# A change to a kernel

A Trainium2 kernel in raw Bass for eight cores. Each change is traced through the code before it is run; then its result is given, and at the end why.

## The inputs

From the reference program:

~~~python
D_MODEL = 1024
BATCH = 8
SEQ = 4096
DEPTH = 1
EPS = 1e-6
D_FF = 2816
CONV_CH = D_MODEL
CONV_WIDTH = 31
HEAD_DIM = 64
N_Q_HEADS = 16
N_KV_HEADS = 4
GROUP = N_Q_HEADS // N_KV_HEADS
WINDOW = 128
BLOCK = WINDOW
N_BUCKETS = 32
MAX_DISTANCE = 128
Q_W = N_Q_HEADS * HEAD_DIM
KV_W = N_KV_HEADS * HEAD_DIM
SPLITS = (2 * CONV_CH, Q_W, KV_W, KV_W, D_MODEL, D_MODEL)
IN_W = sum(SPLITS)
kernel_name = "hybrid_conformer_conv_swa_sink_macaron"
def setup_inputs(seed: int = 0) -> dict:
    key = jax.random.key(seed)
    ks = jax.random.split(key, 24)
    f32 = jnp.float32
    def w(k, shape, fan_in):
        return jax.random.normal(k, shape, f32) * (fan_in ** -0.5)
    def gain(k, n):
        return jnp.ones((n,), f32) + 0.01 * jax.random.normal(k, (n,), f32)
    return {
        "x": jax.random.normal(ks[0], (BATCH, SEQ, D_MODEL), f32),
        "ffn1_norm": gain(ks[1], D_MODEL),
        "ffn1_w_in": w(ks[2], (D_MODEL, 2 * D_FF), D_MODEL),
        "ffn1_w_out": w(ks[3], (D_FF, D_MODEL), D_FF),
        "mix_norm": gain(ks[4], D_MODEL),
        "w_in": w(ks[5], (D_MODEL, IN_W), D_MODEL),
        "conv_dw_kernel": w(ks[6], (CONV_WIDTH, CONV_CH), CONV_WIDTH),
        "conv_dw_bias": 0.01 * jax.random.normal(ks[7], (CONV_CH,), f32),
        "conv_ln_g": gain(ks[8], CONV_CH),
        "conv_ln_b": 0.01 * jax.random.normal(ks[9], (CONV_CH,), f32),
        "conv_w_proj": w(ks[10], (CONV_CH, D_MODEL), CONV_CH),
        "q_norm": gain(ks[11], HEAD_DIM),
        "k_norm": gain(ks[12], HEAD_DIM),
        "attn_sinks": jax.random.normal(ks[13], (N_Q_HEADS,), f32),
        "rel_bias": 0.1 * jax.random.normal(ks[14], (N_BUCKETS, N_Q_HEADS), f32),
        "attn_w_o": w(ks[15], (Q_W, D_MODEL), Q_W),
        "w_out": w(ks[16], (D_MODEL, D_MODEL), D_MODEL),
        "ffn2_norm": gain(ks[17], D_MODEL),
        "ffn2_w_in": w(ks[18], (D_MODEL, 2 * D_FF), D_MODEL),
        "ffn2_w_out": w(ks[19], (D_FF, D_MODEL), D_FF),
    }
~~~

## The kernel

This version passes the check below. Parts that the changes do not touch are left out, as marked.

~~~python
import math
from contextlib import ExitStack
import numpy as np
import concourse.bass as bass
import concourse.mybir as mybir
from concourse.bass_utils import run_bass_kernel_spmd
F32 = mybir.dt.float32
BF16 = mybir.dt.bfloat16
AF = mybir.ActivationFunctionType
ALU = mybir.AluOpType
S = 4096
D = 1024
DFF = 2816
FC = DFF // 128
KC = D // 128
EPS = 1e-6
CW = 31
T = 512
NT = S // T
QS = [(0, 6), (6, 12), (12, 17), (17, 22)]
NSLOT = 11
GRAN = 64
KB = 1024
ENGS = ["pe", "act", "dve", "pool", "sp"]
DMA_GBPS = 0.25e6
DMA_BOTH = 0.16e6
MARGIN = {"sp": 0.5, "pool": 2.0}
TABLE = {AF.Silu: "silu", AF.Tanh: "silu", AF.Exp: "nl", AF.Ln: "nl"}
class View:
    def __init__(self, get, toks, pt=None):
        self.get = get
        self.toks = toks
        self.pt = pt
    @property
    def ap(self):
        return self.get()
class Buf:
    def __init__(self, nc, name, off, shape, dtype):
        self.size = 4 if dtype == F32 else 2
        self.shape = tuple(shape)
        self.off = off
        self.t = nc.alloc_sbuf_tensor_at(name, [128] + list(shape), dtype, offset=off)
        self.idx = np.arange(int(np.prod(shape))).reshape(self.shape)
        self.cache = {}
    def v(self, *ix, p=None, f=None):
        key = str(ix)
        if key not in self.cache:
            el = self.idx[ix].ravel() * self.size + self.off
            self.cache[key] = [int(g) for g in np.unique(el // GRAN)]
        ap = self.t[(slice(None) if p is None else p,) + ix]
        if f:
            ap = f(ap)
        return View(lambda: ap, self.cache[key])
class Tile:
    def __init__(self, n, keep):
        self.n, self.keep = n, keep
        self.banks = None
        self.left = 0
        self.end = 0.0
        self.ops = []
class Op:
    __slots__ = ("eng", "fn", "deps", "cost", "table", "dma", "nbytes", "start", "end", "pos", "val", "raw", "i", "pts", "tag", "gate", "tr", "cast")
class Prog:
    def __init__(self):
        self.ops = []
        self.last_w = {}
        self.readers = {}
        self.last_dma = {}
    def add(self, eng, fn, reads, writes, cost, table=None, dma=None, nbytes=0, after=(), tag=""):
        o = Op()
        o.i = len(self.ops)
        o.eng, o.fn, o.cost, o.table, o.dma, o.nbytes, o.tag = eng, fn, cost, table, dma, nbytes, tag
# ... lines 73 to 110 left out
    def schedule(self):
# ... lines 112 to 124 left out
        bank = [(0.0, b, None) for b in range(8)]
# ... lines 126 to 129 left out
        INF = 1e18
# ... lines 131 to 165 left out
        def begin(e, i):
# ... lines 167 to 171 left out
            elif o.cast:
                for d in trs[-8:]:
                    t = max(t, d.end + 0.2)
                for j in due:
                    if j < i and wait["sp"][j] <= t:
                        return INF
            return t
        while done < len(ops):
            best = None
            due = [i for i in wait["sp"] if ops[i].tr]
            for e in ENGS:
                if not wait[e]:
                    continue
                if e == "pe":
# ... lines 186 to 190 left out
            if best is None:
                held = {}
                for o in ops:
                    for p in o.pts:
                        if p.banks is not None and p.left and left[o.i]:
                            held[p.name] = (o.i, o.tag, o.eng, [(ops[d].i, ops[d].tag, ops[d].eng) for d in o.deps if d in set(x.i for x in ops) and left[d] or d in wait[ops[d].eng]])
                raise ValueError(held, [(e, [(i, ops[i].tag, ops[i].eng) for i in sorted(wait[e])[:4]], len(bank)) for e in ENGS if wait[e]])
            t, e = best
            if e == "pe":
# ... lines 200 to 247 left out
            for p in o.pts:
# ... lines 249 to 251 left out
                if p.left == 0:
                    for b in p.banks:
                        bank.append((p.end, b, p))
                    bank.sort(key=lambda x: x[:2])
            o.pos = len(order[e])
            order[e].append(o)
            done += 1
            placed[pick] = True
            for s in succ[pick]:
                lat = 0.0 if (ops[s].eng == e and o.dma is None) else 0.2
                if ops[s].dma is not None:
                    lat += MARGIN[ops[s].eng]
                ready[s] = max(ready[s], o.end + lat)
                left[s] -= 1
                if not left[s]:
                    wait[ops[s].eng][s] = ready[s]
        self.order = order
        self.span = max(o.end for o in ops)
    def waits(self):
# ... lines 271 to 276 left out
        for o in seq:
            k = known[o.eng]
            need = []
            for d in o.deps:
                p = self.ops[d]
                if p.dma is None and o.dma is None and p.eng == o.eng and (o.eng == "pe" or d not in o.raw):
                    continue
                need.append(p)
            need.sort(key=lambda p: -p.end)
            w = {}
            for p in need:
# ... lines 288 to 291 left out
                for a, b in snap[p.i].items():
                    if k.get(a, 0) < b:
                        k[a] = b
            if o.dma is not None:
                dcnt[o.dma] = dcnt.get(o.dma, 0) + 16
                o.val = (o.dma, dcnt[o.dma])
# ... lines 298 to 302 left out
            snap[o.i] = s
            out[o.eng].append((list(w.items()), o))
        return out
def build():
    nc = bass.Bass("TRN2", target_bir_lowering=False, dynamic_dma_scratch_size=8192)
    es = ExitStack()
    P = Prog()
    def din(name, shape, dtype=F32):
        return nc.dram_tensor(name, shape, dtype, kind="ExternalInput").ap()
    def scr(name, shape, dtype):
        return nc.dram_tensor(name, shape, dtype).ap()
    x_d = din("x", [S, D])
    w1u_d = din("w1u", [FC, 128, 2048])
    w1d_d = din("w1d", [FC, 128, D])
    w2u_d = din("w2u", [FC, 128, 2048])
    w2d_d = din("w2d", [FC, 128, D])
    wb_d = din("wb", [16, 128, 2048])
    wq_d = din("wq", [6, 128, 2048])
    wm_d = din("wm", [8, 128, 2048])
    wo_d = din("wo", [4, 128, 2048])
    kk_d = din("kk", [8, 128, 768])
    cmask_d = din("cmask", [128, 8])
    eb_d = din("eb", [128, 4096])
    g1_d = din("g1", [D])
    g2_d = din("g2", [D])
    g3_d = din("g3", [D])
    lng_d = din("lng", [D])
    lnb_d = din("lnb", [D])
    cb_d = din("cb", [D])
    qkg_d = din("qkg", [128, 2])
    snk_d = din("snk", [128, 8])
    eye_d = din("eye", [128, 128])
    out_d = nc.dram_tensor("out", [S, D], F32, kind="ExternalOutput").ap()
    x1_d = scr("x1", [S, D], F32)
    x2_d = scr("x2", [S, D], F32)
    xn2_d = scr("xn2", [S, D], BF16)
    xn3_d = scr("xn3", [S, D], BF16)
    z_d = scr("z_s", [8, 128, 16, 256], BF16)
    cact_d = scr("cact_s", [S, D], BF16)
    sig_d = scr("sig_s", [NT, 16, 128, 512], F32)
    base = (nc.sbuf_base + 63) // 64 * 64
    top = [0]
    def buf(name, kb, shape, dtype):
        off = base + int(kb * KB)
        n = int(np.prod(shape)) * (4 if dtype == F32 else 2)
        assert off % 64 == 0 and off + n <= nc.sbuf_usable_end, (name, off + n)
        return Buf(nc, name, off, shape, dtype)
    gA = buf("gA", 0, [D], F32)
# ... lines 351 to 353 left out
    hid = [buf("hid%d" % i, [104, 110, 198][i], [6, T], BF16) for i in range(3)]
    wup = [buf("wup%d" % i, 116 + 6 * i, [KC, 256], BF16) for i in range(NSLOT)]
    wdn = [buf("wdn%d" % i, 120 + 6 * i, [D], BF16) for i in range(NSLOT)]
    hidX = buf("hidX", 176, [6, T], BF16)
    ident = buf("ident", 170, [128], BF16)
    xnA = [buf("xnA%d" % i, 182 + 2 * i, [D], BF16) for i in range(4)]
    tfA = [buf("tfA%d" % i, 190 + 2 * i, [T], F32) for i in range(4)]
    junkA = buf("junkA", 204, [D], BF16)
    lnb = buf("lnb_t", 4, [D], F32)
    lng = buf("lng_t", 190, [D], F32)
    y = buf("y", 8, [16, D], F32)
    hB = [buf("hB%d" % i, [206, 72, 80, 88, 96][i], [KC, T], BF16) for i in range(5)]
    cbias = buf("cbias", 104, [D], F32)
    so = [buf("so%d" % i, [108, 110, 172, 174, 176, 178][i], [D], BF16) for i in range(6)]
    wG = [buf("wG%d" % i, 116 + 4 * i, [KC, 256], BF16) for i in range(4)]
    wS = [buf("wS%d" % i, 132 + 4 * i, [KC, 256], BF16) for i in range(3)]
    zfm = [buf("zfm%d" % i, 144 + 4 * i, [16, 128], BF16) for i in range(2)]
    zsh = [buf("zsh%d" % i, 152 + 4.0625 * i, [16, 130], BF16) for i in range(4)]
    kk = [buf("kk%d" % i, 168.5 + 1.5 * i, [16 * 48], BF16) for i in range(2)]
    toep = [buf("toep%d" % i, 172 + 3 * i, [4, 3, 128], BF16) for i in range(3)]
    tfB = [buf("tfB%d" % i, [0, 2, 182, 184, 186, 188][i], [T], F32) for i in range(6)]
    EB = [buf("EB%d" % i, [194, 198, 202, 112][i], [D], F32) for i in range(4)]
    hMs = [buf("hM%d" % i, [88, 64][i], [KC, T], BF16) for i in range(2)]
    qns = [buf("qn%d" % i, [96, 206][i], [KC, T], BF16) for i in range(2)]
    kn = buf("kn", 72, [2, 8, 128], BF16)
    vb = buf("vb", 76, [8, 256], BF16)
    ob = [buf("o%d" % i, [80, 152][i], [KC, T], BF16) for i in range(2)]
    wQ = [buf("wQ%d" % i, [116, 120, 124, 128, 144, 148][i], [KC, 256], BF16) for i in range(6)]
    sq = [buf("sq%d" % i, 160 + i, [T], BF16) for i in range(3)]
    rs = [buf("rs%d" % i, 163 + 2 * i, [T], F32) for i in range(3)]
    et = [buf("et%d" % i, 169 + 2 * i, [2, T], BF16) for i in range(2)]
    pt = [buf("pt%d" % i, 173 + 2 * i, [2, T], BF16) for i in range(4)]
    tfM = [buf("tfM%d" % i, 182 + 2 * i, [T], F32) for i in range(4)]
    sg = [buf("sg%d" % i, 132 + 2 * i, [T], F32) for i in range(6)]
    xnM = [buf("xnM%d" % i, 104 + 2 * i, [D], BF16) for i in range(2)]
    gC = buf("gC", 190, [D], F32)
    xM = [buf("xM%d" % i, [0, 4, 108, 8, 12][i], [D], F32) for i in range(5)]
    wM = [buf("wM%d" % i, 8 + 4 * i, [KC, 256], BF16) for i in range(8)]
    wO = [buf("wO%d" % i, 40 + 4 * i, [2, D], BF16) for i in range(4)]
    cact = buf("cact", 56, [KC, T], BF16)
    mg = buf("mg", 64, [KC, T], BF16)
    sm = 214
    bones = buf("bones", sm, [128], BF16)
    ones = buf("ones", sm + 0.25, [64], BF16)
    mh = buf("mh", sm + 0.375, [8], F32)
    qkg = buf("qkg_t", sm + 0.4375, [2], F32)
    snk = buf("snk_t", sm + 0.5, [8], F32)
    ssb = [buf("ss%d" % i, sm + 0.5625 + 0.0625 * i, [4], F32) for i in range(4)]
    msb = [buf("ms%d" % i, sm + 0.8125 + 0.0625 * i, [4], F32) for i in range(4)]
    rsb = [buf("rstd%d" % i, sm + 1.0625 + 0.0625 * i, [4], F32) for i in range(4)]
    cmask = buf("cmask_t", sm + 1.3125, [8], BF16)
    bst = [buf("bst%d" % i, sm + 1.375 + 0.0625 * i, [12], F32) for i in range(4)]
    bmv = [buf("bmv%d" % i, sm + 1.625 + 0.0625 * i, [4, 2], F32) for i in range(2)]
    brs = [buf("brs%d" % i, sm + 1.75 + 0.0625 * i, [4], F32) for i in range(2)]
    ps = es.enter_context(nc.psum_tensor("ps", [128, 8, 512], F32))
    npt = [0]
    def bank(n=1, keep=0):
        npt[0] += 1
        p = Tile(n, keep)
        p.name = ("ps", npt[0])
        return p
    def PS(p, j=0, f=None):
        def get():
            a = ps[:, p.banks[j], :]
            return f(a) if f else a
        return View(get, [p.name], p)
    class Ring:
        def __init__(self, items):
            self.items, self.n = items, 0
        def next(self):
            r = self.items[self.n % len(self.items)]
            self.n += 1
            return r
    def mm(outs, mms, ins, cost, tag="", after=()):
        def fn(e):
            inst = None
            for (o, l, r, st, sp) in mms():
                inst = e.matmul(o, l, r, start=st, stop=sp)
            return inst
        return P.add("pe", fn, ins, outs, cost, tag=tag, after=after)
    def mm8(p, lhs, rhs, ins, k=KC, cols=512, tag="", after=()):
        return mm([PS(p)], lambda: [(ps[:, p.banks[0], 0:cols], lhs(i), rhs(i), i == 0, i == k - 1) for i in range(k)], ins,
                  k * (cols / 2400.0 + 0.0025), tag, after)
    def act(out, in_, func, n, bias=0.0, scale=1.0, accum=None, tag=""):
        ins = [in_]
        if isinstance(bias, View):
            ins.append(bias)
        outs = [out]
        if accum is not None:
            outs.append(accum)
        def fn(e):
            kw = dict(out=out.ap, in_=in_.ap, func=func, bias=bias.ap if isinstance(bias, View) else bias, scale=scale)
            if accum is not None:
                kw["accum_out"] = accum.ap
            return e.activation(**kw)
        return P.add("act", fn, ins, outs, max(0.29, 0.10 + n / 1200.0) + (0.08 if accum is not None else 0.0),
                     table=TABLE.get(func), tag=tag)
    def dve(fn, ins, outs, n, fixed=0.07, tag=""):
        return P.add("dve", fn, ins, outs, max(0.26, fixed + n / 960.0), tag=tag)
    def pool(fn, ins, outs, cost, tag=""):
        return P.add("pool", fn, ins, outs, cost, tag=tag)
    def dma(q, key, out, in_, ins, outs, nbytes, transpose=False, after=(), tag=""):
        if transpose:
            fn = lambda e: e.dma_start_transpose(out=out, in_=in_)
            cost = 4.8 * nbytes / (T * D * 2)
        else:
            fn = lambda e: e.dma_start(out=out, in_=in_)
            cost = 0.42 if q == "sp" else 0.7
        o = P.add(q, fn, ins, outs, cost, dma=key, nbytes=nbytes, after=after, tag=tag)
        o.tr = transpose
        o.cast = q == "pool" and nbytes >= 1 << 18
        return o
    def bcast_row(key, dst, src, after=()):
        dma("sp", key, dst.v().ap, src.partition_broadcast(128), [], [dst.v()], 128 * D * 4, after=after)
    dma("pool", "c5", ident.v().ap, eye_d, [], [ident.v()], 128 * 128 * 4)
    pool(lambda e: e.memset(mh.t[:], -0.5), [], [mh.v()], 0.2)
    def small_consts(after):
        dma("sp", "c2", qkg.v().ap, qkg_d, [], [qkg.v()], 1024, after=after)
        dma("sp", "c3", snk.v().ap, snk_d, [], [snk.v()], 4096, after=after)
        dma("pool", "c6", cmask.v().ap, cmask_d, [], [cmask.v()], 128 * 32, after=after)
        pool(lambda e: e.memset(ones.t[:], 1.0), [], [ones.v()], 0.2)
        pool(lambda e: e.memset(bones.t[:], 0.0), [], [bones.v()], 0.2)
        P.add("dve", lambda e: e.memset(bones.t[0:64, 0:64], 1.0), [], [bones.v()], 0.2)
        P.add("dve", lambda e: e.memset(bones.t[64:128, 64:128], 1.0), [], [bones.v()], 0.2)
        dve(lambda e: e.tensor_scalar_mul(out=qkg.t[:, 1:2], in0=qkg.t[:, 1:2], scalar1=8.0), [qkg.v()], [qkg.v()], 2)
# ... lines 479 to 482 left out
        s_, m_, r_ = ssb[k // 4], msb[k // 4], rsb[k // 4]
        c = slice(k % 4, k % 4 + 1)
        act(junk.v(), xblk.v(), AF.Square, D, accum=s_.v(c))
# ... lines 486 to 496 left out
    def load_tr(key, dst, src, row0, rtok, after=(), tag=""):
        return dma("sp", key, dst.v().ap, src[row0:row0 + T, :], rtok, [dst.v()], T * D * 2, transpose=True, after=after, tag=tag)
    def ffn(tag, wu_d, wd_d, x_src, x_tok, x_dst, dst_tok, first_norm, xn_src, xn_dst):
# ... lines 500 to 506 left out
        def load_x(s, i, after=()):
            got = []
            for tb in range(4):
                r0 = (4 * s + i) * T + tb * 128
                b = xb[4 * i + tb]
                got.append(dma("sp", "x%d" % (4 * i + tb), b.v().ap, x_src[r0:r0 + 128, :], [(x_tok, r0 // 128)], [b.v()], 128 * D * 4,
                               after=after, tag="x load"))
                if first_norm and (s, i, tb) == (0, 0, 0):
                    bcast_row("c0", gA, g1_d)
            return got
        def make_h(s, i):
            if first_norm:
                for tb in range(4):
                    xn = xnAr.next()
                    norm_block(xb[4 * i + tb], gA, xn, junkA, True)
                    hv = hs[i].v(slice(None), slice(128 * tb, 128 * tb + 128))
                    dma("sp", "t%d" % ((4 * i + tb) % 4), hv.ap, xn.t[:], [xn.v()], [hv], 128 * D * 2, transpose=True)
            else:
                r0 = (4 * s + i) * T
                load_tr("hA%d" % i, hs[i], xn_src, r0, [("xn3", r0 // 128 + tb) for tb in range(4)])
# ... lines 527 to 541 left out
        def slot(f):
            slot_of[f] = slots[cnt[0] % NSLOT]
            cnt[0] += 1
        def load_up(f, after=()):
            sl = slot_of[f]
            return dma("pool", "wu%d" % sl, wup[sl].v().ap, wu_d[f].rearrange("p (k n) -> p k n", n=256), [], [wup[sl].v()],
                       128 * 2048 * 4, after=after)
        def load_dn(f, after=()):
            sl = slot_of[f]
            return dma("pool", "wd%d" % sl, wdn[sl].v().ap, wd_d[f], [], [wdn[sl].v()], 128 * D * 4, after=after)
        def load_w(f, after=()):
            slot(f)
            load_up(f, after)
            load_dn(f, after)
        last = [None]
        def up(i, f0, f1, hd, base=0, keep=0):
            for f in range(f0, f1):
                sl = slot_of[f]
                ba, bb = bank(keep=keep), bank(keep=keep)
                for b, c0 in ((ba, 0), (bb, 128)):
                    last[0] = mm8(b, lambda kc, sl=sl, c0=c0: wup[sl].t[:, kc, c0:c0 + 128], lambda kc, i=i: hs[i].t[:, kc, :],
                                  [wup[sl].v(), hs[i].v()], tag="up")
                tf = tfAr.next()
                act(tf.v(), PS(ba), AF.Silu, T)
                hv = hd.v(f - f0 + base)
                dve(lambda e, v=PS(bb), tf=tf, hv=hv: e.tensor_tensor(out=hv.ap, in0=v.ap, in1=tf.t[:], op=ALU.mult),
                    [PS(bb), tf.v()], [hv], T)
# ... lines 569 to 581 left out
        def finish(s, i):
            for tb in range(4):
                r0 = (4 * s + i) * T + tb * 128
                xt = xb[4 * i + tb]
                dma("sp", "x%d" % (4 * i + tb), x_dst[r0:r0 + 128, :], xt.t[:], [xt.v()], [(dst_tok, r0 // 128)], 128 * D * 4)
                if xn_dst is not None:
                    k = xnAr.n % 4
                    xn = xnAr.next()
                    norm_block(xt, gB, xn, junkA, True)
                    dma("sp", "xo%d" % k, xn_dst[r0:r0 + 128, :], xn.t[:], [xn.v()], [("xn2", r0 // 128)], 128 * D * 2)
# ... lines 592 to 616 left out
            def pend(f0=f0, f1=f1, hd=hds[3]):
                down(3, f0, f1, hd)
# ... lines 619 to 646 left out
                    def pend(s=s, q=q, i=i, f0=f0, f1=f1, hd=hd):
                        down(i, f0, f1, hd)
                        if q == 3:
                            finish(s, i)
                            if s == 0:
                                load_x(1, i)
                                make_h(1, i)
# ... lines 654 to 658 left out
    def load_pair(key, dst, src):
        dma("pool", key, dst.v().ap, src.rearrange("p (k n) -> p k n", n=256), [], [dst.v()], 128 * 2048 * 4, tag="w")
    def load_kk(c):
        dma("pool", "kk%d" % (c % 2), kk[c % 2].v().ap, kk_d[c], [], [kk[c % 2].v()], 128 * 768 * 4)
# ... lines 663 to 667 left out
    def load_hb(t):
        load_tr("hB%d" % (t % 5), hB[t % 5], xn2_d, t * T, [("xn2", 4 * t + tb) for tb in range(4)], tag="hB")
# ... lines 670 to 704 left out
    def conv(s, c):
# ... lines 706 to 708 left out
        for G in range(4):
# ... lines 710 to 716 left out
            mm([PS(b)], lambda b=b, tp=tp, G=G: [
                (ps[:, b.banks[0], gi * 128:gi * 128 + 128], zs.t[:, 4 * G + gi, 2 - j:130 - j], tp.t[:, gi, j, :], j == 0, j == 2)
                for gi in range(4) for j in range(3)], [tp.v(), zs.v(slice(4 * G, 4 * G + 4))], 12 * 0.058, tag="conv")
            ch = 128 * c + 32 * G
            yv = y.v(slice(None), slice(ch, ch + 32), f=lambda a: a.rearrange("p r (g c) -> p g r c", g=4))
            dve(lambda e, v=PS(b, f=lambda a: a.rearrange("p (g r c) -> p g r c", g=4, r=16)), yv=yv, ch=ch: e.tensor_tensor(
                out=yv.ap, in0=v.ap,
                in1=cbias.t[:, ch:ch + 32].rearrange("p (g o c) -> p g o c", g=4, o=1).to_broadcast([128, 4, 16, 8]), op=ALU.add),
                [PS(b), cbias.v()], [yv], T, tag="conv")
    ln_n = [0]
    def lnorm(s, rows):
        n = len(rows)
        k = ln_n[0] % 2
        ln_n[0] += 1
        mv, rv = bmv[k], brs[k]
        for q, r in enumerate(rows):
            st = bst[r % 4]
            for j in range(2):
                dve(lambda e, r=r, j=j, st=st: e.bn_stats(out=st.t[:, 6 * j:6 * j + 6], in_=y.t[:, r, 512 * j:512 * j + 512]),
                    [y.v(r, slice(512 * j, 512 * j + 512))], [st.v(slice(6 * j, 6 * j + 6))], 512, tag="ln")
            dve(lambda e, q=q, st=st: e.bn_aggr(out=mv.t[:, q, :], in_=st.t[:]), [st.v()], [mv.v(q)], 50, tag="ln")
        pool(lambda e: e.tensor_scalar(out=rv.t[:, 0:n], in0=mv.t[:, 0:n, 1], scalar1=1.0, scalar2=4 * EPS,
                                       op0=ALU.mult, op1=ALU.add), [mv.v()], [rv.v()], 1.4, tag="ln")
        pool(lambda e: e.tensor_tensor(out=rv.t[:, 0:n], in0=rv.t[:, 0:n], in1=mh.t[:, 0:n], op=ALU.pow), [rv.v(), mh.v()], [rv.v()], 2.0, tag="ln")
        for q, r in enumerate(rows):
            yv = y.v(r)
            dve(lambda e, q=q, yv=yv: e.scalar_tensor_tensor(out=yv.ap, in0=yv.ap, scalar=mv.t[:, q, 0:1], in1=lng.t[:],
                                                             op0=ALU.subtract, op1=ALU.mult), [yv, mv.v(), lng.v()], [yv], D, tag="ln")
            dve(lambda e, q=q, yv=yv: e.scalar_tensor_tensor(out=yv.ap, in0=yv.ap, scalar=rv.t[:, q:q + 1], in1=lnb.t[:],
                                                             op0=ALU.mult, op1=ALU.add), [yv, rv.v(), lnb.v()], [yv], D, tag="ln")
            k_ = sor[s].n % len(sor[s].items)
            o = sor[s].next()
            act(o.v(), yv, AF.Silu, D, tag="ln")
            dma("sp", "so%d" % k_, cact_d.rearrange("(s m r) d -> s r m d", s=2, r=16)[s, r], o.t[:], [o.v()], [("cact", s, r)], 128 * D * 2, tag="ln")
    def load_hm(t):
        return load_tr("hM%d" % (t == 1), hMs[t == 1], xn2_d, t * T, [("xn2", 4 * t + tb) for tb in range(4)], tag="hM")
    def load_wq(j, after):
        dma("pool", "wQ%d" % j, wQ[j].v().ap, wq_d[j].rearrange("p (k n) -> p k n", n=256), [], [wQ[j].v()], 128 * 2048 * 4, after=after)
    for t in range(4):
        load_hb(t)
# ... lines 757 to 769 left out
        load_pair("wS%d" % k, wS[k], wb_d[8 + k])
    ng, ns = 2, 2
    for step in seq:
        if step[0] == "glu":
            if ng < 16:
                load_pair("wG%d" % (ng % 4), wG[ng % 4], wb_d[ng % 8])
                ng += 1
            glu(step[1], step[2])
            if step == ("glu", 0, 6):
                load_hb(4)
                bcast_row("c0", lng, lng_d)
                bcast_row("c1", lnb, lnb_d)
        elif step[0] == "gate":
            if ns < 16:
                load_pair("wS%d" % (ns % 3), wS[ns % 3], wb_d[8 + ns % 8])
                ns += 1
            m_ = gates(step[1], step[2])
            if step == ("gate", 0, 7):
                for t in range(5, 8):
                    load_hb(t)
            if step in (("gate", 0, 3), ("gate", 0, 5)):
                for j in range(step[2] - 3, step[2] - 1):
                    dma("sp", "eb%d" % j, EB[j].v().ap, eb_d[:, j * D:(j + 1) * D], [], [EB[j].v()], 128 * D * 4, after=[m_])
            if step == ("gate", 0, 7):
                for j in range(4):
                    act(EB[j].v(), EB[j].v(), AF.Exp, D)
                act(snk.v(), snk.v(), AF.Exp, 8)
            if step == ("gate", 1, 4):
                for j in range(6):
                    load_wq(j, [])
                load_hm(0)
        elif step[0] == "conv":
            conv(step[1], step[2])
        else:
            lnorm(step[1], range(step[2], step[3]))
    sqr, rsr, etr, ptr, tfMr, sgr, xMr, xnMr = (Ring(sq), Ring(rs), Ring(et), Ring(pt), Ring(tfM), Ring(sg), Ring(xM[:3]), Ring(xnM))
    def qkv(t, units):
        qn, hM = qns[t % 2], hMs[t == 1]
        slots = [(4 * t + n) % 8 for n in range(4)]
        for j in units:
            if j >= 10:
                vproj(t, j - 10)
                continue
            w = wQ[j // 2]
            c0 = 128 * (j % 2)
            b = bank(keep=3)
            mm8(b, lambda kc, w=w, c0=c0: w.t[:, kc, c0:c0 + 128], lambda kc: hM.t[:, kc, :], [w.v(), hM.v()], tag="qkv")
            s_ = sqr.next()
            act(s_.v(), PS(b), AF.Square, T, tag="qkv")
            b2 = bank()
            mm([PS(b2)], lambda b2=b2, s_=s_: [(ps[:, b2.banks[0], :], bones.t[:], s_.t[:], True, True)], [s_.v(), bones.v()], 0.31, tag="bones")
            r_ = rsr.next()
            act(r_.v(), PS(b2), AF.Ln, T, bias=64 * EPS, tag="qkv")
            act(r_.v(), r_.v(), AF.Exp, T, scale=-0.5, tag="qkv")
            if j < 8:
                ov = qn.v(j)
                gi = 0
            else:
                s0 = slots[0]
                ov = kn.v(j - 8, slice(s0, s0 + 4), f=lambda a: a.rearrange("p a n -> p (a n)"))
                gi = 1
            dve(lambda e, v=PS(b), r_=r_, ov=ov, gi=gi: e.scalar_tensor_tensor(
                out=ov.ap, in0=v.ap, scalar=qkg.t[:, gi:gi + 1], in1=r_.t[:], op0=ALU.mult, op1=ALU.mult),
                [PS(b), r_.v(), qkg.v()], [ov], T, tag="qkv")
    def vproj(t, n):
        hM = hMs[t == 1]
        slots = [(4 * t + n) % 8 for n in range(4)]
        b = bank()
        mm8(b, lambda kc: hM.t[:, kc, 128 * n:128 * n + 128], lambda kc: wQ[5].t[:, kc, :], [wQ[5].v(), hM.v()], cols=256, tag="v")
        vv = vb.v(slots[n])
        dve(lambda e, v=PS(b), vv=vv: e.tensor_copy(out=vv.ap, in_=v.ap[:, 0:256]), [PS(b)], [vv], 256)
    def att(t, n):
        o, qn = ob[t % 2], qns[t % 2]
        blk = 4 * t + n
        roles = [1] if blk == 0 else [0, 1]
        for p in range(2):
            bo = bank(2)
            made = []
            for role in roles:
                ks = (blk - 1 + role) % 8
                bs = bank(2, keep=2)
                last_s = mm([PS(bs)],
                            lambda bs=bs, p=p, ks=ks: [
                                (ps[:, bs.banks[i], :], kn.t[64 * i:64 * i + 64, p, ks, :],
                                 qn.t[64 * i:64 * i + 64, 4 * p:4 * p + 4, 128 * n:128 * n + 128], True, True) for i in range(2)],
                            [kn.v(p, ks), qn.v(slice(4 * p, 4 * p + 4), slice(128 * n, 128 * n + 128))], 0.33, tag="scores")
                e_ = etr.next()
                for i in range(2):
                    act(e_.v(i), PS(bs, i), AF.Exp, T, tag="exp")
                p_ = ptr.next()
                pool(lambda e, e_=e_, p_=p_, j=2 * p + role: e.tensor_tensor(
                    out=p_.t[:].rearrange("p a n -> p (a n)"), in0=e_.t[:].rearrange("p a n -> p (a n)"), in1=EB[j].t[:], op=ALU.mult),
                    [e_.v(), EB[2 * p + role].v()], [p_.v()], 2.2, tag="pt")
                made.append((role, ks, p_))
            for role, ks, p_ in made:
                st, sp = role == roles[0], role == roles[-1]
                def mms(bo=bo, p_=p_, ks=ks, st=st, sp=sp, p=p):
                    out = []
                    for i in range(2):
                        out.append((ps[64 * i:64 * i + 64, bo.banks[0], :], vb.t[:, ks, 64 * (2 * p + i):64 * (2 * p + i) + 64], p_.t[:, i, :], st, sp))
                    for i in range(2):
                        out.append((ps[64 * i:64 * i + 64, bo.banks[1], :], ones.t[:], p_.t[:, i, :], st, sp))
                    return out
                mm([PS(bo)], mms, [p_.v(), vb.v(ks), ones.v()], 0.56, tag="av", after=[last_s])
            d_ = tfMr.next()
            dve(lambda e, v=PS(bo, 1), d_=d_, p=p: e.tensor_tensor(
                out=d_.t[:].rearrange("p (g q) -> p g q", q=128), in0=v.ap.rearrange("p (g q) -> p g q", q=128),
                in1=snk.t[:, 4 * p:4 * p + 4].rearrange("p (g o) -> p g o", o=1).to_broadcast([128, 4, 128]), op=ALU.add),
                [PS(bo, 1), snk.v()], [d_.v()], T, tag="den")
            act(d_.v(), d_.v(), AF.Ln, T, tag="den")
            act(d_.v(), d_.v(), AF.Exp, T, scale=-1.0, tag="den")
            ov = o.v(slice(4 * p, 4 * p + 4), slice(128 * n, 128 * n + 128))
            dve(lambda e, v=PS(bo, 0), d_=d_, ov=ov: e.tensor_tensor(
                out=ov.ap, in0=v.ap.rearrange("p (g q) -> p g q", q=128),
                in1=d_.t[:].rearrange("p (g q) -> p g q", q=128), op=ALU.mult), [PS(bo, 0), d_.v()], [ov], T, tag="o")
    def merge(t, fcs):
        o = ob[t % 2]
        for fc in fcs:
            sgs = []
            for j in range(2):
                k = sgr.n % 6
                s_ = sgr.next()
                got = dma("sp", "ms%d" % k, s_.v().ap, sig_d[t, 2 * fc + j], [("sig", t, 2 * fc + j)], [s_.v()], 128 * T * 4, tag="sg")
                sgs.append((s_, got))
            for j, src, c0 in ((0, cact, 128), (1, o, 0)):
                b = bank()
                mm8(b, lambda kc, fc=fc, c0=c0: wM[fc].t[:, kc, c0:c0 + 128], lambda kc, src=src: src.t[:, kc, :], [wM[fc].v(), src.v()], tag="merge")
                s_ = sgs[j][0]
                dve(lambda e, v=PS(b), s_=s_: e.scalar_tensor_tensor(out=s_.t[:], in0=s_.t[:], scalar=1.0, in1=v.ap,
                                                                     op0=ALU.add, op1=ALU.mult), [PS(b), s_.v()], [s_.v()], T, tag="merge")
            mv = mg.v(fc)
            pool(lambda e, mv=mv, sgs=sgs: e.tensor_tensor(out=mv.ap, in0=sgs[0][0].t[:], in1=sgs[1][0].t[:], op=ALU.add),
                 [sgs[0][0].v(), sgs[1][0].v()], [mv], 1.3, tag="mg")
    def outp(t, tbs):
        for tb in tbs:
            r0 = t * T + 128 * tb
# ... lines 906 to 908 left out
            else:
                kx = xMr.n % 3
                xt = xMr.next()
            got = dma("sp", "xm%d" % kx, xt.v().ap, x1_d[r0:r0 + 128, :], [("x1", r0 // 128)], [xt.v()], 128 * D * 4, tag="xm")
            for hf in range(2):
                b = bank()
                mm8(b, lambda kc, tb=tb: mg.t[:, kc, 128 * tb:128 * tb + 128],
                    lambda kc, hf=hf: wO[kc // 2].t[:, kc % 2, 512 * hf:512 * hf + 512],
                    [mg.v(slice(None), slice(128 * tb, 128 * tb + 128))] + [w.v() for w in wO], tag="outp")
                xv = xt.v(slice(512 * hf, 512 * hf + 512))
                dve(lambda e, v=PS(b), xv=xv: e.scalar_tensor_tensor(out=xv.ap, in0=v.ap, scalar=0.5, in1=xv.ap,
                                                                     op0=ALU.mult, op1=ALU.add), [PS(b), xv], [xv], T, tag="outp")
            dma("sp", "xm%d" % kx, x2_d[r0:r0 + 128, :], xt.t[:], [xt.v()], [("x2", r0 // 128)], 128 * D * 4, tag="x2")
            kn_ = xnMr.n % 2
            xn = xnMr.next()
            norm_block(xt, gC, xn, xn, False)
            dma("sp", "xo%d" % kn_, xn3_d[r0:r0 + 128, :], xn.t[:], [xn.v()], [("xn3", r0 // 128)], 128 * D * 2, tag="xn3")
    def load_m(j):
        dma("pool", "wM%d" % j, wM[j].v().ap, wm_d[j].rearrange("p (k n) -> p k n", n=256), [], [wM[j].v()], 128 * 2048 * 4, after=[m_])
    def load_o(j):
        dma("pool", "wO%d" % j, wO[j].v().ap, wo_d[j].rearrange("p (k n) -> p k n", n=D), [], [wO[j].v()], 128 * 2048 * 4, after=[m_])
    def load_cact(t):
        load_tr("cact", cact, cact_d, t * T, [("cact", t // 4, r) for r in range(16)], tag="cact")
    for j in range(2):
        load_m(j)
    m_ = load_hm(1)
    for j in range(2, 8):
        load_m(j)
# ... lines 937 to 941 left out
    for t in range(NT + 1):
# ... lines 943 to 946 left out
        for n in range(4):
            if t < NT:
                att(t, n)
            if t + 1 < NT:
                qkv(t + 1, [[8, 0, 1, 2], [3, 10, 11, 9], [4, 5, 6], [7, 12, 13]][n])
            if t and n < 3:
                merge(t - 1, [range(0, 2), range(2, 5), range(5, 8)][n])
            if t and n == 3:
                outp(t - 1, range(4))
    ffn("c", w2u_d, w2d_d, x2_d, "x2", out_d, "out", False, xn3_d, None)
    P.schedule()
    lists = P.waits()
    fin = {}
    for o in P.ops:
        if o.dma is not None:
            fin[o.val[0]] = max(fin.get(o.val[0], 0), o.val[1])
    keys = [e for e in ENGS if e != "sp"] + sorted(fin)
    sems = {k: es.enter_context(nc.semaphore("s_" + k)) for k in keys}
    with es:
        with nc.Block() as block:
            def emit(name):
                def body(e):
                    for ws, o in lists[name]:
                        for k, v in ws:
                            e.wait_ge(sems[k], v)
                        inst = o.fn(e)
                        inst.then_inc(sems[o.val[0]], 16 if o.dma is not None else 1)
                    if name == "sp":
                        for k, v in fin.items():
                            e.wait_ge(sems[k], v)
                return body
            block.tensor(emit("pe"))
            block.scalar(emit("act"))
            block.vector(emit("dve"))
            block.gpsimd(emit("pool"))
            block.sync(emit("sp"))
    build.prog = P
    return nc
def bucket_of(d):
    if d < 16:
        return d
    val = np.log(np.float32(d) / np.float32(16)) / np.float32(math.log(128 / 16)) * np.float32(16)
    return min(16 + int(np.float32(val)), 31)
def lay_out(inp):
    a = {k: np.asarray(v, dtype=np.float32) for k, v in inp.items() if k != "x"}
    def pairs(w1, w2):
        n = w1.shape[1] // 128
        r = lambda w: w.reshape(KC, 128, n, 128).transpose(2, 1, 0, 3)
        return np.ascontiguousarray(np.concatenate([r(w1), r(w2)], axis=3).reshape(n, 128, 2048))
    win = a["w_in"]
    heads = np.array([[(2 * p + i) * 4 + g for i in range(2)] for p in range(2) for g in range(4)])
    rows = (heads[:, :, None] * 64 + np.arange(64)).reshape(-1)
    wq = win[:, 2048:3072][:, rows]
    wqk = np.concatenate([wq, win[:, 3072:3328]], axis=1)
    u = pairs(wqk[:, np.arange(1280).reshape(5, 2, 128)[:, 0].ravel()], wqk[:, np.arange(1280).reshape(5, 2, 128)[:, 1].ravel()])
    v = np.ascontiguousarray(win[:, 3328:3584].reshape(KC, 128, 256).transpose(1, 0, 2).reshape(1, 128, 2048))
    dk = a["conv_dw_kernel"]
    lags = np.zeros((8, 8, 16, 16, 3, 16), np.float32)
    for q in range(16):
        for b in range(3):
            for r in range(16):
                lag = 16 * b + r - q
                if 0 <= lag <= CW - 1:
                    lags[:, :, q, :, b, r] = dk[CW - 1 - lag].reshape(8, 16, 8).transpose(0, 2, 1)
    eb = np.full((128, 2, 2, 2, 4, 128), -1e4, np.float32)
    bk = np.array([bucket_of(d) for d in range(128)])
    kk, qq = np.meshgrid(np.arange(128), np.arange(128), indexing="ij")
    for role in range(2):
        dist = qq + 128 - kk if role == 0 else qq - kk
        ok = (dist >= 0) & (dist < 128)
        for p in range(2):
            for i in range(2):
                for g in range(4):
                    col = a["rel_bias"][bk[np.clip(dist, 0, 127)], (2 * p + i) * 4 + g]
                    eb[:, p, role, i, g, :] = np.where(ok, col, np.float32(-1e4))
    sk = a["attn_sinks"]
    snk = np.zeros((128, 8), np.float32)
    for p in range(2):
        for i in range(2):
            for g in range(4):
                snk[64 * i:64 * i + 64, 4 * p + g] = sk[(2 * p + i) * 4 + g]
    return {
        "w1u": pairs(a["ffn1_w_in"][:, :DFF], a["ffn1_w_in"][:, DFF:]),
        "w1d": a["ffn1_w_out"].reshape(FC, 128, D),
        "w2u": pairs(a["ffn2_w_in"][:, :DFF], a["ffn2_w_in"][:, DFF:]),
        "w2d": a["ffn2_w_out"].reshape(FC, 128, D),
        "wb": np.concatenate([pairs(win[:, 1024:2048], win[:, 0:1024]), pairs(win[:, 3584:4608], win[:, 4608:5632])]),
        "wq": np.concatenate([u, v]),
        "wm": pairs(a["attn_w_o"][rows], a["conv_w_proj"]),
        "wo": np.ascontiguousarray(a["w_out"].reshape(4, 2, 128, D).transpose(0, 2, 1, 3).reshape(4, 128, 2048)),
        "kk": lags.reshape(8, 128, 768),
        "cmask": np.repeat(np.eye(8, dtype=np.float32), 16, axis=0),
        "eb": eb.reshape(128, 4096),
        "g1": a["ffn1_norm"], "g2": a["mix_norm"], "g3": a["ffn2_norm"],
        "lng": a["conv_ln_g"], "lnb": a["conv_ln_b"], "cb": a["conv_dw_bias"],
        "qkg": np.ascontiguousarray(np.stack([np.tile(a["q_norm"], 2), np.tile(a["k_norm"], 2)], axis=1)),
        "snk": snk,
        "eye": np.eye(128, dtype=np.float32),
    }
_NC_CACHE = {}
def kernel(**inputs):
    ncores = 8
    if "nc" not in _NC_CACHE:
        _NC_CACHE["nc"] = build()
    nc = _NC_CACHE["nc"]
    x = np.ascontiguousarray(np.asarray(inputs["x"], dtype=np.float32))
    shared = lay_out(inputs)
    in_maps = [dict(shared, x=x[b]) for b in range(ncores)]
    res = run_bass_kernel_spmd(nc, in_maps, core_ids=list(range(ncores)))
    return np.stack([np.asarray(r["out"], dtype=np.float32) for r in res.results], axis=0)
~~~

## The check

Each version is built for the chip and then run in the instruction-level simulator with its race detector on. The run must end, and the outputs must be finite and agree with the reference within bounds. A version can fail by a data race, a semaphore race, a deadlock, NaN or inf, wrong values, a read of memory that it has not written, or a refusal by the build. The simulator fills memory that was never written with NaN and refuses most reads of bytes that still belong to an earlier tile.

## Change 1, to the kernel above

~~~diff
--- before.py
+++ after.py
@@ -322,7 +322,7 @@
     wo_d = din("wo", [4, 128, 2048])
     kk_d = din("kk", [8, 128, 768])
     cmask_d = din("cmask", [128, 8])
-    eb_d = din("eb", [128, 4096])
+    eb_d = din("eb", [128, 3072])
     g1_d = din("g1", [D])
     g2_d = din("g2", [D])
     g3_d = din("g3", [D])
@@ -372,7 +372,7 @@
     kk = [buf("kk%d" % i, 168.5 + 1.5 * i, [16 * 48], BF16) for i in range(2)]
     toep = [buf("toep%d" % i, 172 + 3 * i, [4, 3, 128], BF16) for i in range(3)]
     tfB = [buf("tfB%d" % i, [0, 2, 182, 184, 186, 188][i], [T], F32) for i in range(6)]
-    EB = [buf("EB%d" % i, [194, 198, 202, 112][i], [D], F32) for i in range(4)]
+    EB = [buf("EB%d" % i, 194 + 6 * i, [3, T], F32) for i in range(2)]
     hMs = [buf("hM%d" % i, [88, 64][i], [KC, T], BF16) for i in range(2)]
     qns = [buf("qn%d" % i, [96, 206][i], [KC, T], BF16) for i in range(2)]
     kn = buf("kn", 72, [2, 8, 128], BF16)
@@ -381,8 +381,8 @@
     wQ = [buf("wQ%d" % i, [116, 120, 124, 128, 144, 148][i], [KC, 256], BF16) for i in range(6)]
     sq = [buf("sq%d" % i, 160 + i, [T], BF16) for i in range(3)]
     rs = [buf("rs%d" % i, 163 + 2 * i, [T], F32) for i in range(3)]
-    et = [buf("et%d" % i, 169 + 2 * i, [2, T], BF16) for i in range(2)]
-    pt = [buf("pt%d" % i, 173 + 2 * i, [2, T], BF16) for i in range(4)]
+    et = [buf("et%d" % i, 169 + 3 * i, [3, T], BF16) for i in range(2)]
+    pt = [buf("pt%d" % i, [175, 178, 112][i], [3, T], BF16) for i in range(3)]
     tfM = [buf("tfM%d" % i, 182 + 2 * i, [T], F32) for i in range(4)]
     sg = [buf("sg%d" % i, 132 + 2 * i, [T], F32) for i in range(6)]
     xnM = [buf("xnM%d" % i, 104 + 2 * i, [D], BF16) for i in range(2)]
@@ -788,11 +788,13 @@
                 for t in range(5, 8):
                     load_hb(t)
             if step in (("gate", 0, 3), ("gate", 0, 5)):
-                for j in range(step[2] - 3, step[2] - 1):
-                    dma("sp", "eb%d" % j, EB[j].v().ap, eb_d[:, j * D:(j + 1) * D], [], [EB[j].v()], 128 * D * 4, after=[m_])
+                j = (step[2] - 3) // 2
+                dma("sp", "eb%d" % j, EB[j].v().ap, eb_d[:, j * 1536:(j + 1) * 1536].rearrange("p (a n) -> p a n", n=T), [], [EB[j].v()],
+                    128 * 1536 * 4, after=[m_])
             if step == ("gate", 0, 7):
-                for j in range(4):
-                    act(EB[j].v(), EB[j].v(), AF.Exp, D)
+                for j in range(2):
+                    for i in range(3):
+                        act(EB[j].v(i), EB[j].v(i), AF.Exp, T)
                 act(snk.v(), snk.v(), AF.Exp, 8)
             if step == ("gate", 1, 4):
                 for j in range(6):
@@ -841,36 +843,59 @@
     def att(t, n):
         o, qn = ob[t % 2], qns[t % 2]
         blk = 4 * t + n
-        roles = [1] if blk == 0 else [0, 1]
+        new, old = blk % 8, (blk - 1) % 8
+        lo = 0 if blk else 1
+        mp = slice(None) if blk else slice(0, 64)
+        rows = range(2) if blk else range(1)
+        q0 = 128 * n
         for p in range(2):
+            bs = bank(3, keep=2)
+            keys = [old, new]
+            def scores(bs=bs, p=p):
+                out = []
+                for hf in range(lo, 2):
+                    for i in range(2):
+                        out.append((ps[:, bs.banks[i], 256 * hf:256 * hf + 256], kn.t[64 * i:64 * i + 64, p, keys[hf], :],
+                                    qn.t[64 * i:64 * i + 64, 4 * p:4 * p + 4, q0 + 64 * hf:q0 + 64 * hf + 64], True, True))
+                for i in range(2):
+                    for r in rows:
+                        out.append((ps[64 * r:64 * r + 64, bs.banks[2], 256 * i:256 * i + 256],
+                                    kn.t[64 * i:64 * i + 64, p, keys[1 - r], 64 * r:64 * r + 64],
+                                    qn.t[64 * i:64 * i + 64, 4 * p:4 * p + 4, q0 + 64 * r:q0 + 64 * r + 64], True, True))
+                return out
+            kv = [kn.v(p, k) for k in keys[lo:]]
+            last_s = mm([PS(bs)], scores, kv + [qn.v(slice(4 * p, 4 * p + 4), slice(q0, q0 + 128))], 0.45, tag="scores")
+            e_, p_ = etr.next(), ptr.next()
+            for i in range(3):
+                c = slice(256 * lo, T) if i < 2 else slice(None)
+                pp = None if i < 2 else mp
+                f = (lambda a, c=c: a[:, c]) if i < 2 else (lambda a: a[mp, :])
+                act(e_.v(i, c, p=pp), PS(bs, i, f), AF.Exp, T, tag="exp")
+                ev, pv, bv = e_.v(i, c, p=pp), p_.v(i, c, p=pp), EB[p].v(i, c, p=pp)
+                pool(lambda e, ev=ev, pv=pv, bv=bv: e.tensor_tensor(out=pv.ap, in0=ev.ap, in1=bv.ap, op=ALU.mult),
+                     [ev, bv], [pv], 1.15, tag="pt")
             bo = bank(2)
-            made = []
-            for role in roles:
-                ks = (blk - 1 + role) % 8
-                bs = bank(2, keep=2)
-                last_s = mm([PS(bs)],
-                            lambda bs=bs, p=p, ks=ks: [
-                                (ps[:, bs.banks[i], :], kn.t[64 * i:64 * i + 64, p, ks, :],
-                                 qn.t[64 * i:64 * i + 64, 4 * p:4 * p + 4, 128 * n:128 * n + 128], True, True) for i in range(2)],
-                            [kn.v(p, ks), qn.v(slice(4 * p, 4 * p + 4), slice(128 * n, 128 * n + 128))], 0.33, tag="scores")
-                e_ = etr.next()
-                for i in range(2):
-                    act(e_.v(i), PS(bs, i), AF.Exp, T, tag="exp")
-                p_ = ptr.next()
-                pool(lambda e, e_=e_, p_=p_, j=2 * p + role: e.tensor_tensor(
-                    out=p_.t[:].rearrange("p a n -> p (a n)"), in0=e_.t[:].rearrange("p a n -> p (a n)"), in1=EB[j].t[:], op=ALU.mult),
-                    [e_.v(), EB[2 * p + role].v()], [p_.v()], 2.2, tag="pt")
-                made.append((role, ks, p_))
-            for role, ks, p_ in made:
-                st, sp = role == roles[0], role == roles[-1]
-                def mms(bo=bo, p_=p_, ks=ks, st=st, sp=sp, p=p):
-                    out = []
+            def mms(bo=bo, p_=p_, p=p):
+                out = []
+                oc = [ps[:, b, :].rearrange("p (g h q) -> p h g q", g=4, h=2) for b in bo.banks]
+                for w in range(2):
+                    def lhs(i, k, r=None):
+                        rr = slice(None) if r is None else slice(64 * r, 64 * r + 64)
+                        return ones.t[rr, :] if w else vb.t[rr, k, 64 * (2 * p + i):64 * (2 * p + i) + 64]
+                    for hf in range(lo, 2):
+                        for i in range(2):
+                            out.append((oc[w][64 * i:64 * i + 64, hf], lhs(i, keys[hf]),
+                                        p_.t[:, i, 256 * hf:256 * hf + 256].rearrange("p (g q) -> p g q", g=4), True, False if hf in rows else True))
+                for w in range(2):
+                    def lhs(i, k, r=None):
+                        rr = slice(None) if r is None else slice(64 * r, 64 * r + 64)
+                        return ones.t[rr, :] if w else vb.t[rr, k, 64 * (2 * p + i):64 * (2 * p + i) + 64]
                     for i in range(2):
-                        out.append((ps[64 * i:64 * i + 64, bo.banks[0], :], vb.t[:, ks, 64 * (2 * p + i):64 * (2 * p + i) + 64], p_.t[:, i, :], st, sp))
-                    for i in range(2):
-                        out.append((ps[64 * i:64 * i + 64, bo.banks[1], :], ones.t[:], p_.t[:, i, :], st, sp))
-                    return out
-                mm([PS(bo)], mms, [p_.v(), vb.v(ks), ones.v()], 0.56, tag="av", after=[last_s])
+                        for r in rows:
+                            out.append((oc[w][64 * i:64 * i + 64, r], lhs(i, keys[1 - r], r),
+                                        p_.t[64 * r:64 * r + 64, 2, 256 * i:256 * i + 256].rearrange("p (g q) -> p g q", g=4), r < lo, True))
+                return out
+            mm([PS(bo)], mms, [p_.v(), ones.v()] + [vb.v(k) for k in keys[lo:]], 0.85, tag="av", after=[last_s])
             d_ = tfMr.next()
             dve(lambda e, v=PS(bo, 1), d_=d_, p=p: e.tensor_tensor(
                 out=d_.t[:].rearrange("p (g q) -> p g q", q=128), in0=v.ap.rearrange("p (g q) -> p g q", q=128),
@@ -1009,6 +1034,7 @@
                 if 0 <= lag <= CW - 1:
                     lags[:, :, q, :, b, r] = dk[CW - 1 - lag].reshape(8, 16, 8).transpose(0, 2, 1)
     eb = np.full((128, 2, 2, 2, 4, 128), -1e4, np.float32)
+    ebx = np.zeros((128, 2, 3, 2, 4, 64), np.float32)
     bk = np.array([bucket_of(d) for d in range(128)])
     kk, qq = np.meshgrid(np.arange(128), np.arange(128), indexing="ij")
     for role in range(2):
@@ -1019,6 +1045,12 @@
                 for g in range(4):
                     col = a["rel_bias"][bk[np.clip(dist, 0, 127)], (2 * p + i) * 4 + g]
                     eb[:, p, role, i, g, :] = np.where(ok, col, np.float32(-1e4))
+    for p in range(2):
+        for i in range(2):
+            ebx[:, p, i, 0] = eb[:, p, 0, i, :, :64]
+            ebx[:, p, i, 1] = eb[:, p, 1, i, :, 64:]
+            ebx[:64, p, 2, i] = eb[:64, p, 1, i, :, :64]
+            ebx[64:, p, 2, i] = eb[64:, p, 0, i, :, 64:]
     sk = a["attn_sinks"]
     snk = np.zeros((128, 8), np.float32)
     for p in range(2):
@@ -1036,7 +1068,7 @@
         "wo": np.ascontiguousarray(a["w_out"].reshape(4, 2, 128, D).transpose(0, 2, 1, 3).reshape(4, 128, 2048)),
         "kk": lags.reshape(8, 128, 768),
         "cmask": np.repeat(np.eye(8, dtype=np.float32), 16, axis=0),
-        "eb": eb.reshape(128, 4096),
+        "eb": ebx.reshape(128, 3072),
         "g1": a["ffn1_norm"], "g2": a["mix_norm"], "g3": a["ffn2_norm"],
         "lng": a["conv_ln_g"], "lnb": a["conv_ln_b"], "cb": a["conv_dw_bias"],
         "qkg": np.ascontiguousarray(np.stack([np.tile(a["q_norm"], 2), np.tile(a["k_norm"], 2)], axis=1)),
~~~

### Trace

1. Hunks in order.
 - `eb_d` shrinks from 4096 to 3072 columns.
 - `EB` becomes two buffers of `[3, T]` F32 at 194 and 200.
 - `et` becomes `[3, T]` BF16 at 169 and 172. `pt` becomes three of `[3, T]` at 175, 178 and 112.
 - The eb loads become one 1536-column DMA per `j`, under keys eb0 and eb1. The Exp pass runs over 2 x 3 slices.
 - `att` is rewritten: one 3-bank score tile, three exps and three pool multiplies per `p`, and one "av" op writing the two banks of `bo`.
 - `lay_out` builds `ebx` and returns it reshaped to 3072 columns.

2. Placement.
 - `EB[0]` takes 3*512*4 = 6144 B, so 194 to 200. `EB[1]` covers 200 to 206. The three old buffers there also covered 194 to 206.
 - `et` is 3072 B each: 169 to 172 and 172 to 175. `rs` ends at 169.
 - `pt` covers 175 to 181 and 112 to 115. `tfM` starts at 182, `xM[2]` ends at 112 and `wQ[0]` starts at 116.
 - No overlap appears between the new `EB`, `et` and `pt` and the other buffers of this phase. Reuse from earlier phases goes through the `Buf.v` tokens, which come from byte offsets.

3. The EB load. Step ("gate", 0, 3) gives `j = (3 - 3) // 2 = 0` and step 5 gives j = 1. The source slices are 0:1536 and 1536:3072, each viewed as `[128, 3, 512]`, the shape of the buffer. The Exp loop at ("gate", 0, 7) reads `EB[j].v(i)` for all three i, so every byte is loaded before its use. Closed by `for i in range(3)`.

4. Does `ebx` hold the right entries?
 - Slot i, half 0 is role 0 (old block), queries 0:64. Half 1 is role 1 (new block), queries 64:128.
 - Slot 2, partitions 0:64 is role 1, keys 0:64, queries 0:64. Partitions 64:128 is role 0, keys 64:128, queries 64:128.
 - The omitted pieces are new keys at or above 64 with queries below 64 (negative distance), and old keys below 64 with queries at or above 64 (distance at least 65 + 64 = 129 when k = 63, q = 64).
 - All omitted pairs are masked. The decomposition is exact.

5. Scores for blk = 5, p = 0: `keys = [4, 5]`, `lo = 0`, `rows = range(2)`.
 - hf 0 writes columns 0:256 of banks 0 and 1 of the tile with key slot 4. hf 1 writes 256:512 with slot 5.
 - The third bank gets r = 0 with `keys[1]`, columns 0:64, and r = 1 with `keys[0]`, columns 64:128. This matches step 4.
 - Each matmul is start and stop in one. A later start in the bank clears bits but not data, so finished scores survive.

6. Row tiles. In the third bank, i = 0 contracts partitions 0:64 and i = 1 contracts 64:128, and both write partitions 64r of one bank. The removed code gave each i its own bank. The Trainium skill's PSUM page says two TensorE writes from different row tiles into one bank x quadrant can collide. Here (i=0, r=0) and (i=1, r=0) are two matmuls apart with no wait between them. The second half of "av" does the same with r = 0 and r = 1 on partitions 64i. This is a real chip hazard. Whether the simulator reports it within one engine is not settled by the printed lines, so it stays open.

7. Exp and multiply. The two per-head slots use columns `256 * lo` onward, and slot 2 uses partitions `mp`. For blk 0, lo = 1, so columns 256:512 and partitions 0:64 are read, which are exactly those written. The pool op reads only SBUF (`ev`, `bv`). Its outputs cover what "av" reads for blk 0: `p_.t[:, i, 256:512]` and `p_.t[0:64, 2, ...]`. No unwritten byte is read.

8. Slots. `bank(3, keep=2)` needs three banks and appears meant to leave two, which is what `bo` needs. The lines that test `keep` are left out. "av" is now a single op that takes `bo` and depends on `last_s` and `p_`. The score banks are freed by the exps, and with two `et` and three `pt` buffers the oldest user is an earlier "av" that needs two banks. No cycle shows in the printed lines.

9. The "av" op for blk = 5. `oc[w]` views the bank as p, h, g, q, so half h takes columns g*128 + h*64 + q. The issue order for w = 0 is:
 - hf=0, i=0: partitions 0:64, columns h=0, start True, stop False.
 - hf=0, i=1: partitions 64:128, columns h=0, start True, stop False.
 - hf=1, i=0: partitions 0:64, columns h=1, start True, stop False.
 - hf=1, i=1: partitions 64:128, columns h=1, start True, stop False.
 
 The same follows for w = 1. Then come the half-row matmuls with start `r < lo`, which is `0 < 0` and `1 < 0`, both False.

10. Do the h=0 sums survive the h=1 start? By the Trainium skill's PSUM page, a start matmul clears the written bits over the whole 2 KiB bank on the quadrants it writes, not only over its own columns. So hf=1, i=0 clears the bits of the h=0 columns on partitions 0:64, and hf=1, i=1 does so on 64:128. Only the h=1 bits are set afterwards. The r=0 matmul has start False and meets clear bits at h=0, so it overwrites. The r=1 matmul meets set bits at h=1 and adds properly.

11. Does something set the h=0 bits again between? The remaining entries of the first w loop for w = 1 go to `bo.banks[1]`, another bank. In the second loop the first entry touching bank 0 at i=0 is r=0 itself. Nothing restores the bits. The group at h=0 is open (stop False) when the second start arrives. "conv" in the same kernel closes each `gi` group before the next start, so it is not exposed.

12. Effect. For every block but blk 0, queries 0:64 lose the whole contribution of the old key block, in numerator (bank 0) and denominator (bank 1) alike. Query 0 of each block then attends to itself and the sink only, in place of 128 keys. The ratio is finite, since the diagonal block always has the query's own key and the sink is added. For blk 0, lo = 1: hf=1 starts and stops, then r=0 has start `0 < 1` True and covers h=0 alone. h=1 data stays and is final, so blk 0 is right.

13. Size. 31 of 32 blocks have half their queries wrong. An average over up to 128 value rows becomes one over q + 1 rows, an error of order one in early queries' attention output. It passes through `merge` and `outp` into x2 and on to the output. That should exceed an agreement bound.

14. Ranking. The cleared bits in step 10 follow from the issue order inside one op, so they occur on every schedule. The row-tile hazard in step 6 is possible on the chip, less surely seen in simulation. The bank budget is only partly visible. The forecast is a run that ends with finite but wrong values.

Verdict before the run: it gives wrong values (chance of passing: 8 in 100).

### Result

The version failed with a data race.

~~~text
PsumBankConflict: PSUM bank conflict (core 0): PE WRITE(ps) and the earlier PE WRITE(ps) both use PSUM bank 5, partitions 0-31, and nothing orders them: the earlier instruction is PE instruction #7292 and engine PE is only synchronized with PE instructions through #7279. PSUM collision: two Tensor Engine matmuls from different row tiles (stationary operands at SBUF partitions 0 and 64, tiling mode 64x64) write the same PSUM bank quadrant (partitions 0-63 and 0-63) without ordering. The PE array runs different row tiles of one tiling mode concurrently; on trn2 this is NRT error 1004 (PSUM_COLLISION) at 4 or more fp32 columns per matmul and silently wrong sums at 1-2 columns.
Prior Instruction I-8656 :  PE Matmult out=[dt.float32@ps_set+2560:[[4096, 64], [1, 256]]] in=[dt.bfloat16@qn0_144_set:[[4096, 64], [512, 4], [1, 64]], dt.bfloat16@kn_146_set:[[2048, 64], [1, 64]]] start_tensor_calc=True stop_tensor_calc=True tile_size=(64, 64) tile_position=(0, 0) 
Current Instruction I-8657 :  PE Matmult out=[dt.float32@ps_set+2816:[[4096, 64], [1, 256]]] in=[dt.bfloat16@qn0_144_set+262144:[[4096, 64], [512, 4], [1, 64]], dt.bfloat16@kn_146_set+131072:[[2048, 64], [1, 64]]] start_tensor_calc=True stop_tensor_calc=True tile_size=(64, 64) tile_position=(64, 0)  update:S[s_pe]++1
~~~

## Trying a fix

Step 6 found it: I-8656 and I-8657 are its (i=0, r=0) and (i=1, r=0), at bank 5 columns 0 and 256 (offsets 2560, 2816), stationary partitions 0 and 64. Its "av" twin gets the same fence, and step 10's second start is issued after the first half's sums close.

~~~diff
--- before.py
+++ after.py
@@ -67,4 +67,5 @@
         self.readers = {}
         self.last_dma = {}
+        self.fence = set()
     def add(self, eng, fn, reads, writes, cost, table=None, dma=None, nbytes=0, after=(), tag=""):
         o = Op()
@@ -280,5 +281,5 @@
             for d in o.deps:
                 p = self.ops[d]
-                if p.dma is None and o.dma is None and p.eng == o.eng and (o.eng == "pe" or d not in o.raw):
+                if o.i not in self.fence and p.dma is None and o.dma is None and p.eng == o.eng and (o.eng == "pe" or d not in o.raw):
                     continue
                 need.append(p)
@@ -852,11 +853,11 @@
             bs = bank(3, keep=2)
             keys = [old, new]
-            def scores(bs=bs, p=p):
+            def scores(hd, bs=bs, p=p):
                 out = []
                 for hf in range(lo, 2):
-                    for i in range(2):
+                    for i in (range(2) if hd == 0 else []):
                         out.append((ps[:, bs.banks[i], 256 * hf:256 * hf + 256], kn.t[64 * i:64 * i + 64, p, keys[hf], :],
                                     qn.t[64 * i:64 * i + 64, 4 * p:4 * p + 4, q0 + 64 * hf:q0 + 64 * hf + 64], True, True))
-                for i in range(2):
+                for i in [hd]:
                     for r in rows:
                         out.append((ps[64 * r:64 * r + 64, bs.banks[2], 256 * i:256 * i + 256],
@@ -865,5 +866,8 @@
                 return out
             kv = [kn.v(p, k) for k in keys[lo:]]
-            last_s = mm([PS(bs)], scores, kv + [qn.v(slice(4 * p, 4 * p + 4), slice(q0, q0 + 128))], 0.45, tag="scores")
+            kv.append(qn.v(slice(4 * p, 4 * p + 4), slice(q0, q0 + 128)))
+            first_s = mm([PS(bs)], lambda f=scores: f(0), kv, 0.33, tag="scores")
+            last_s = mm([PS(bs)], lambda f=scores: f(1), kv, 0.12, tag="scores", after=[first_s])
+            P.fence.add(last_s.i)
             e_, p_ = etr.next(), ptr.next()
             for i in range(3):
@@ -876,25 +880,23 @@
                      [ev, bv], [pv], 1.15, tag="pt")
             bo = bank(2)
-            def mms(bo=bo, p_=p_, p=p):
+            def mms(h, part, bo=bo, p_=p_, p=p):
                 out = []
                 oc = [ps[:, b, :].rearrange("p (g h q) -> p h g q", g=4, h=2) for b in bo.banks]
+                rr = slice(64 * h, 64 * h + 64) if part else slice(None)
+                k = keys[1 - h] if part else keys[h]
                 for w in range(2):
-                    def lhs(i, k, r=None):
-                        rr = slice(None) if r is None else slice(64 * r, 64 * r + 64)
-                        return ones.t[rr, :] if w else vb.t[rr, k, 64 * (2 * p + i):64 * (2 * p + i) + 64]
-                    for hf in range(lo, 2):
-                        for i in range(2):
-                            out.append((oc[w][64 * i:64 * i + 64, hf], lhs(i, keys[hf]),
-                                        p_.t[:, i, 256 * hf:256 * hf + 256].rearrange("p (g q) -> p g q", g=4), True, False if hf in rows else True))
-                for w in range(2):
-                    def lhs(i, k, r=None):
-                        rr = slice(None) if r is None else slice(64 * r, 64 * r + 64)
-                        return ones.t[rr, :] if w else vb.t[rr, k, 64 * (2 * p + i):64 * (2 * p + i) + 64]
                     for i in range(2):
-                        for r in rows:
-                            out.append((oc[w][64 * i:64 * i + 64, r], lhs(i, keys[1 - r], r),
-                                        p_.t[64 * r:64 * r + 64, 2, 256 * i:256 * i + 256].rearrange("p (g q) -> p g q", g=4), r < lo, True))
+                        lhs = ones.t[rr, :] if w else vb.t[rr, k, 64 * (2 * p + i):64 * (2 * p + i) + 64]
+                        rhs = p_.t[rr, 2, 256 * i:256 * i + 256] if part else p_.t[:, i, 256 * h:256 * h + 256]
+                        out.append((oc[w][64 * i:64 * i + 64, h], lhs, rhs.rearrange("p (g q) -> p g q", g=4),
+                                    not part or h < lo, part or h not in rows))
                 return out
-            mm([PS(bo)], mms, [p_.v(), ones.v()] + [vb.v(k) for k in keys[lo:]], 0.85, tag="av", after=[last_s])
+            steps = [(h, part) for h in range(2) for part in (False, True) if (h in rows if part else h >= lo)]
+            prev = last_s
+            for h, part in steps:
+                prev = mm([PS(bo)], lambda f=mms, h=h, part=part: f(h, part),
+                          [p_.v(), ones.v()] + [vb.v(k) for k in keys[lo:]], 0.22, tag="av", after=[prev])
+                if (h, part) != steps[0]:
+                    P.fence.add(prev.i)
             d_ = tfMr.next()
             dve(lambda e, v=PS(bo, 1), d_=d_, p=p: e.tensor_tensor(
~~~

Head 1's third-bank scores wait for head 0's. The "av" op becomes four ops, two for block 0, each later one waiting for the one before, and each column half closes before the next start. No bank or SBUF byte is added. The left-out lines of waits() must honour a PE wait on itself, likely so since other engines use one for raw dependences. More PE ops also alter the schedule, a smaller risk. Chance of passing: 80 in 100.

The patched version passed the check.

The run confirms that the left-out lines of `waits()`, about which the forecast guessed, honour a PE wait on itself. The patch cures the collision but over-orders: in "av" one fence between the r=0 and r=1 matmuls would do, and the full-height ones need none of their own. Neither the "av" fences nor the new start order was run alone, nor the patched version on a chip.

## Why change 1 failed

The deciding rule stands in the message and on the Trainium skill's PSUM page: different row tiles of one tiling mode may not write one bank and quadrant without order between them, and disjoint columns do not help. Before the change, `bs.banks[i]` gave each row tile its own bank, and "av" contracted all 128 partitions. A chip would be harmed: the skill page measures error 1004 at four or more fp32 columns, and 256 are written here.

The trace in hindsight. Step 6 found the pair but left it open, saying that whether the simulator reports it "within one engine is not settled". Step 14 then ranked it below the cleared bits. That assumed a same-engine collision might escape the check. The printed lines do not settle what the check reports, but they spoke for a collision that a detector could find: one `fn` issues all the matmuls without waits, the bank and partitions coincide, and the 256 columns lie well inside the range for which the skill page gives error 1004. The race detector is on, and wrong values are compared only when the run ends.

Step 6 also puts the pair "two matmuls apart". That holds for later blocks; in blk 0, where `rows = range(1)`, they are adjacent, as in the message.

Steps 9 to 12 stand by the skill page as a second fault, which no run showed: the hf=1 start clears the bits of the hf=0 columns while that half's sums are open. The patched version lacks it, since each half is closed before the other half's start.

To carry over. When a change packs matmuls that contract fewer than 128 partitions into fewer PSUM banks, list for each bank and quadrant the start partitions of the stationary operands. Two row tiles of one tiling mode there with nothing that orders them can collide, even inside one op and at disjoint columns.
